# A change to a kernel

A Trainium2 kernel in raw Bass. Each change is traced through the code before it is run; then its result is given, and at the end why.

## The inputs

From the reference program:

~~~python
D_MODEL = 1024
BATCH = 1
SEQ = 1024
DEPTH = 1
M_WIDTH = D_MODEL // 2
M_HEADS = 4
M_HEAD_DIM = M_WIDTH // M_HEADS
M_CHUNK = 64
M_CONV = 4
N_WIDTH = D_MODEL - M_WIDTH
N_HEADS = 8
N_KV_GROUPS = 2
N_HEAD_DIM = N_WIDTH // N_HEADS
KV_WIDTH = N_KV_GROUPS * N_HEAD_DIM
CMP_BLOCK = 32
CMP_STRIDE = 16
CMP_HIDDEN = 2 * N_HEAD_DIM
SLC_BLOCK = 64
SLC_TOPK = 16
WINDOW = 512
NSA_Q_BLOCK = 32
ROPE_THETA = 10000.0
MOE_GROUPS = 4
EXPERTS_PER_GROUP = 8
N_EXPERTS = MOE_GROUPS * EXPERTS_PER_GROUP
TOP_K_IN_GROUP = 2
EXPERT_FF = D_MODEL // 2
MOE_ROW_BLOCK = 128
RMS_EPS = 1e-6
IN_WIDTHS = (M_WIDTH, M_WIDTH, M_WIDTH, M_WIDTH, M_HEADS, M_HEADS, N_WIDTH, KV_WIDTH, KV_WIDTH, KV_WIDTH, KV_WIDTH, KV_WIDTH, KV_WIDTH, 3 * N_HEADS)
IN_WIDTH = sum(IN_WIDTHS)
kernel_name = 'hybrid_mlstm_nsa_hmoe_block'
~~~

The reference program's inputs, by name, type and shape:

~~~text
x: float32 [1, 1024, 1024]
c: float32 [1, 1024]
positions: int32 [1, 1024]
ada_w: float32 [1, 1024, 6144]
ada_b: float32 [1, 6144]
norm_mix_pre: float32 [1, 1024]
norm_mix_post: float32 [1, 1024]
norm_ffn_pre: float32 [1, 1024]
norm_ffn_post: float32 [1, 1024]
w_in: float32 [1, 1024, 3360]
mlstm_conv_w: float32 [1, 4, 1024]
mlstm_gate_b: float32 [1, 8]
mlstm_head_norm: float32 [1, 512]
cmp_pe_k: float32 [1, 32, 64]
cmp_w1_k: float32 [1, 2048, 128]
cmp_w2_k: float32 [1, 128, 64]
cmp_pe_v: float32 [1, 32, 64]
cmp_w1_v: float32 [1, 2048, 128]
cmp_w2_v: float32 [1, 128, 64]
w_out: float32 [1, 1024, 1024]
router_grp_w: float32 [1, 1024, 4]
router_grp_b: float32 [1, 4]
router_exp_w: float32 [1, 1024, 32]
router_exp_b: float32 [1, 32]
expert_w1: float32 [1, 32, 1024, 512]
expert_w3: float32 [1, 32, 1024, 512]
expert_w2: float32 [1, 32, 512, 1024]
~~~

## The kernel

This version passes the check below. Parts that the changes do not touch are left out, as marked.

~~~python
from contextlib import ExitStack
import numpy as np
import concourse.bass as bass
from concourse import mybir
F32 = mybir.dt.float32
I32 = mybir.dt.int32
BF16 = mybir.dt.bfloat16
ALU = mybir.AluOpType
ACT = mybir.ActivationFunctionType
AX = mybir.AxisListType
P = 128
S = D = 1024
NT = S // P
KT = D // P
CH = S // 512
HD = 64
# ... lines 17 to 22 left out
NE = 32
# ... lines 24 to 28 left out
COS, SIN = 8192, 9216
CONV = 10240
MKT = 12294
# ... lines 32 to 34 left out
QT = RING0 + 8192
KSL, KWN, KCT = QT + 4096, QT + 5120, QT + 6144
VV = QT + 8224
MQT = VV + 2048
YM = MQT + 4096
SMALL = YM + 4096
WORDS = 53200
MH_SCALE = float(np.float32(P ** -0.5))
TWO_PI = 2 * np.pi
PI2_MID = float(np.round((TWO_PI - 6.28125) * 2 ** 21) / 2 ** 21)
PI2 = (6.28125, PI2_MID, TWO_PI - 6.28125 - PI2_MID)
# ... lines 46 to 53 stand in the diff
TWICE = ORDER.index(3)
assert ORDER[TWICE + 1] == NE
CAP_STEPS = (7, 14, 27)
# ... lines 57 to 61 left out
STEP_ROWS = [rows_of(place) for place in ORDER]
# ... lines 63 to 65 left out
    first, last = [], []
# ... lines 67 to 85 left out
OVER_FILLS = [[16 * fills[j] for j in slots] for slots in OVER_SLOT]
# ... lines 87 to 92 stand in the diff
    jobs += [("tok", t) for t in range(NT)] + [("kwn", c) for c in range(CH)] + ["gT"]
    for j in range(4):
        jobs += [("q", j, c) for c in range(CH)] + [("ada", 4)] * (j == 2)
    jobs += ["gcol", ("ada", 5)] + [(n, c) for n in ("kc", "ksl", "vc") for c in range(CH)] + [("ada", 6)]
    for j in range(4):
        jobs += [("mq", j, c) for c in range(CH)] + [("ada", 6 + j)] * (j > 0)
    for j in range(4):
        jobs += [("mk", j, c) for c in range(CH)] + [("ada", 10 + j)] * (j < 2)
    jobs += [("chid", 0), ("chid", 1), "kcmp", "vcmp"]
    jobs += [("mv", t) for t in range(NT)]
    jobs += [("S", 0), ("kr", 0)]
    for c in range(NT):
# ... lines 105 to 117 stand in the diff
    w_out = d["w_out"].rearrange("(k p) n -> p k n", p=P)
# ... lines 119 to 133 left out
IT_KWN, IT_NQ, IT_KC, IT_MQ, IT_MK, IT_MV, IT_MO = 4, 6, 7, 10, 12, 16, 19
# ... lines 135 to 141 stand in the diff
            return ctx.enter_context(nc.semaphore(name))
        arena = ctx.enter_context(nc.sbuf_tensor("arena", [P, WORDS], F32))
        ps = ctx.enter_context(nc.psum_tensor("ps", [P, 8, 512], F32))
        def view(at, *shape, parts=P):
            n = int(np.prod(shape))
            v = arena[0:parts, at:at + n]
            if len(shape) == 2:
                v = v.rearrange("p (a b) -> p a b", b=shape[1])
            if len(shape) == 3:
                v = v.rearrange("p (a b c) -> p a b c", b=shape[1], c=shape[2])
            return v
        small = [SMALL]
        def tiny(*shape, parts=P, dt=F32):
            at = small[0]
            small[0] += int(np.prod(shape))
            assert small[0] <= WORDS
            v = view(at, *shape, parts=parts)
            return v if dt is F32 else v.bitcast(dt)
# ... lines 160 to 164 left out
        ring = [view(RING0, KT, 512), view(RING0 + 4096, KT, 512), view(RING2, KT, 512)]
# ... lines 166 to 170 left out
        xn = view(XN, NT, D)
# ... lines 172 to 192 left out
        ident_b = tiny(P // 2).bitcast(BF16)
# ... lines 194 to 197 left out
        mod = tiny(48)
        scale1, shift1, scale2, shift2 = (tiny(KT) for _ in range(4))
# ... lines 200 to 216 left out
        eps_col = tiny(1)
# ... lines 218 to 232 left out
        d_old = nc.dram_tensor("d_old", (32, 1), F32).ap()
# ... lines 234 to 240 stand in the diff
        silu_c, ada_summed = sem("silu_c"), sem("ada_summed")
# ... lines 242 to 262 left out
        probs_T = [[view(MKT + 5120 + 512 * (2 * i + g), 512) for g in range(2)] for i in range(2)]
        out_T = [view(MKT + 7168 + 512 * k, 512) for k in range(2)]
        scaled = [view(KCT + 512 + 512 * k, 8, HD) for k in range(2)]
        mask_s, mask_w = view(10240, S), view(10240 + S, 640)
        ones_sq = view(MKT + 9472, P)
# ... lines 268 to 277 stand in the diff
        iota_b, iota128 = view(MKT + 10604, NB), view(MKT + 10476, P)
        iota32, iota8, iota4 = view(MKT + 10388, NE), view(MKT + 10420, 8), view(MKT + 10428, 4)
        iota8m, iota4m = view(MKT + 10432, 8), view(MKT + 10440, 4)
        iota_o = view(MKT + 10340, NOV)
        tile_no = view(MKT + 10460, 2 * NT)
        key_bias, pos_id = view(MKT + 10664, NE), view(MKT + 10700, 1)
        lane_hot = view(RING0, NT * P).bitcast(BF16).rearrange("p (n l) -> p n l", l=P)
# ... lines 285 to 292 stand in the diff
        row_f64, row_f32 = tiny(CAP_STEPS[2] - CAP_STEPS[0]), tiny(NE - CAP_STEPS[2] + CAP_STEPS[1] - CAP_STEPS[0])
# ... lines 294 to 309 left out
        rank, slot, far = (route(NT, NE) for _ in range(3))
# ... lines 311 to 315 left out
        key, place, shrink, cap, excess, over, over_inc, base, jump, ones32, own = (route(NE) for _ in range(11))
# ... lines 317 to 345 left out
        d_x2 = nc.dram_tensor("d_x2", (S, D), F32).ap()
        scale_f, shift_f = view(QT + 8192, KT), view(QT + 8200, KT)
        d_mod = nc.dram_tensor("d_mod", (4, D), F32).ap()
        d_xn = nc.dram_tensor("d_xn", (2 * S, D), F32).ap()
        d_y = nc.dram_tensor("d_y", (2 * S, D), F32).ap()
        scores_ready, row_max, probs_ready = sem("scores_ready"), sem("row_max"), sem("probs_ready")
        turn_done, turned_read = [[sem(f"{n}{g}") for g in range(2)] for n in ("turn_done", "turned_read")]
        pv_done, out_copied, heads_done = sem("pv_done"), sem("out_copied"), sem("heads_done")
# ... lines 354 to 361 stand in the diff
        x2_stored, x2_in = [sem(f"x2_stored{i}") for i in range(2)], [sem(f"x2_in{t}") for t in range(NT)]
# ... lines 363 to 370 left out
        mod_hop = sem("mod_hop")
# ... lines 372 to 378 stand in the diff
            return [0] if kind == "c" else list(range(max(0, t - 4) if kind == "w" else 0, t + 1))
# ... lines 380 to 444 left out
        def evacuate_turned(eng, copy, e, g):
            q = TURN[e[1:]]
            eng.wait_ge(turn_done[g], TURNED_AT[(e[1:], g)])
            if q >= 2:
                eng.wait_ge(pv_done, q - 1)
            copy(probs_T[q % 2][g], ps[:, 4 + g, :]).then_inc(turned_read[g], 1)
        def turned_at(k, rows):
# ... lines 452 to 470 stand in the diff
            ring_slot.append(slot_)
            ring_total[slot_] += 16 * len(pieces)
            ring_want.append(ring_total[slot_])
        def end_stage(eng, k):
            eng.drain().then_inc(stage_end[k], 1)
            eng.wait_ge(stage_end[k], 4)
        def chain(eng, step):
            count = [0]
            def link(ins):
                count[0] += 1
                ins.then_inc(step, 1)
                eng.wait_ge(step, count[0])
# ... lines 483 to 488 left out
        def _(sp):
            rows = [(0, "ada_b"), (48, "norm_mix_pre"), (56, "norm_mix_post"), (64, "norm_ffn_pre"),
                    (72, "norm_ffn_post"), (80, "c"), (88, "mlstm_head_norm")]
            for at_row, name in rows:
                src = d[name].rearrange("(r p) -> r p", p=P)
                sp.dma_start(vec[at_row:at_row + src.shape[0], :], src).then_inc(vec_in, 16)
            sp.dma_start(vec[92:124, :], d["mlstm_conv_w"].rearrange("j (r p) -> (j r) p", p=P)).then_inc(vec_in, 16)
            def load_ring(i):
                was, j = ring_before[i], ring_slot[i]
                if was in ada_of and ada_of[was] < 4:
                    sp.wait_ge(psum_ready, JOB[("adam", ada_of[was])] + 1)
                elif was in ada_of:
                    sp.wait_ge(ada_summed, ada_of[was] - 3)
                elif was is not None:
                    sp.wait_ge(psum_ready, JOB[last_job[was]] + 1)
                for col, part, src in ITEMS[i][1]:
                    if i == IT_CMP:
                        dst = view(RING2 + col, 16, P)
                    else:
                        dst = ring[j][:, :, col:col + src.shape[2]]
# ... lines 509 to 515 stand in the diff
                for a, n in enumerate("kv"):
                    src = d["cmp_pe_" + n].rearrange("(j o) d -> o d j", o=2)
                    for o in range(2):
                        sp.dma_start(pairs_kv[a][o * HD:(o + 1) * HD, S:S + 16], src[o]).then_inc(const_in, 16)
            sp.dma_start(w2c[:, 0, :], d["cmp_w2_k"]).then_inc(const_in, 16)
            sp.dma_start(w2c[:, 1, :], d["cmp_w2_v"]).then_inc(const_in, 16)
            sp.dma_start(gate_b, d["mlstm_gate_b"].broadcast_to([P, 8])).then_inc(const_in, 16)
            sp.dma_start(freq, d["rope_cols"]).then_inc(const_in, 16)
            sp.dma_start(pos_i, d["positions"].broadcast_to([P, S])).then_inc(const_in, 16)
            for i in range(5, IT_WOUT):
                load_ring(i)
            sp.wait_ge(psum_ready, JOB[("chid", 1)] + 1)
# ... lines 528 to 530 left out
            sp.dma_start(a_old, d_old.rearrange("r a -> a r").broadcast_to([P, 32])).then_inc(decay_in, 16)
# ... lines 532 to 548 left out
            def load_weight(j, n, e):
                src = d[f"expert_w{n}"][bass.ds(e, 1)]
                if n == 2:
                    sp.dma_start(w_down[j], src.rearrange("a (k p) n -> p (a k) n", p=P)).then_inc(w_in[j], 16)
                else:
                    sp.dma_start(w_up[j], src.rearrange("a (p k) n -> p (a k) n", p=P)).then_inc(w_in[j], 16)
            def load_static(v):
                n, q = LOADS[v]
                load_weight(SLOT_OF[LOADS[v]], n, PINNED[ORDER[q]])
# ... lines 558 to 566 left out
            for i, row in enumerate((gm_row, gf_row)):
# ... lines 568 to 596 stand in the diff
                n, q = LOADS[v]
                place = ORDER[q]
                e = sp.value_load(expert_at[place:place + 1, 0:1], min_val=0, max_val=NE - 1)
# ... lines 600 to 619 left out
            def load_residual(t):
                sp.dma_start(x2_back[t], d_x2[t * P:(t + 1) * P, :]).then_inc(x2_in[t], 16)
# ... lines 622 to 626 left out
            sp.wait_ge(y_stored[(NQ + 1) % 2], 16 * (sp_blocks // 2) + STORES[NQ + 1] - 8 * NE)
# ... lines 628 to 634 stand in the diff
                sp.wait_ge(g_done, t + 1)
# ... lines 636 to 638 left out
        def _(pool):
# ... lines 640 to 670 left out
            pool.wait_ge(psum_ready, JOB[("mv", NT - 1)] + 1)
# ... lines 672 to 678 left out
            nc.gpsimd.affine_select(out=mask_w[:, 0:P], in_=mask_w[:, 0:P], compare_op=ALU.is_gt, fill=NEG, base=0,
                                    pattern=[[1, P]], channel_multiplier=-1).then_inc(masks_in, 1)
            end_stage(pool, "C")
            link(nc.gpsimd.memset(ones_sq, 1.0))
            link(nc.gpsimd.memset(ones_b, 1.0))
            link(nc.gpsimd.memset(lower, 0.0))
            link(nc.gpsimd.affine_select(out=lower, in_=lower, compare_op=ALU.is_gt, fill=-1.0, base=0,
                                         pattern=[[1, P]], channel_multiplier=-1))
            for v_, n_, b_ in ((iota32, NE, 0), (iota8, 8, 0), (iota4, 4, 0), (iota8m, 8, -64), (iota4m, 4, -64),
# ... lines 688 to 694 left out
            for n in range(2):
                pool.wait_ge(ring_in[n], ring_want[IT_WOUT + n])
# ... lines 697 to 703 stand in the diff
            def gather_rows(q):
                rows, place = STEP_ROWS[q], ORDER[q]
# ... lines 706 to 710 left out
            def scatter_rows(q):
                rows, place, y = STEP_ROWS[q], ORDER[q], yo[q % 2]
                pool.wait_ge(yo_ready, q + 1)
                for width in parts_of(rows):
                    if width == P:
                        to, at_, y = d_y, row_tok[:, place:place + 1], yo[q % 2]
                    elif width == 64:
                        to, y = d_y.rearrange("r (a n) -> (r a) n", a=2), yo[q % 2][:, 0:512]
                        at_ = row_64[:, place - CAP_STEPS[0]:place - CAP_STEPS[0] + 1]
                    else:
                        to, y = d_y.rearrange("r (a n) -> (r a) n", a=4), yo[q % 2][:, 512:768]
                        j = place - CAP_STEPS[0] if rows == 96 else place - CAP_STEPS[2] + CAP_STEPS[1] - CAP_STEPS[0]
                        at_ = row_32[:, j:j + 1]
# ... lines 724 to 755 left out
        def _(act):
            link = chain(act, act_step)
            was_read(act, "vec")
            nc.scalar.activation(sc_rep, cols[:, 80:88].unsqueeze(2).broadcast_to([P, KT, 32]), ACT.Silu).then_inc(silu_c, 1)
# ... lines 760 to 766 stand in the diff
                                         accum_out=sum_sq[:, t:t + 1]).then_inc(sq_done, 1)
                act.wait_ge(norm_ms, c + 1)
                nc.scalar.activation(rstd[:, 4 * c:4 * c + 4], rstd[:, 4 * c:4 * c + 4], ACT.Sqrt).then_inc(norm_sqrt, 1)
# ... lines 770 to 776 left out
            for k in ON_ACT:
                for c in range(CH):
                    was_read(act, ("hT", c, k))
                nc.scalar.activation(hT[:, k, :], hT[:, k, :], ACT.Identity, scale=scale1[:, k:k + 1],
                                     bias=mod[:, k:k + 1]).then_inc(hT_act, 1)
# ... lines 782 to 884 left out
            for c in range(NT):
# ... lines 886 to 905 left out
                nc.scalar.activation(rs4[:, c % 2, :], ssq4[:, c % 2, :], ACT.Sqrt, scale=1.0 / P,
                                     bias=eps_col).then_inc(h_sqrt, 1)
            act.drain().then_inc(stage_end["C"], 1)
            for e in EVENTS:
                if e[0] == "scores":
# ... lines 911 to 917 left out
                    else:
                        n = key_count(t, kind)
                        for g in range(2):
                            act.wait_ge(row_max, u + g + 1)
                            p_ = probs[kind][g][h][:, 0:n]
                            nc.scalar.activation(p_, p_, ACT.Exp, scale=-1.0, bias=nmax[:, (u + g) % 8:(u + g) % 8 + 1],
                                                 accum_out=sums[:, t % 2, "csw".index(kind), 2 * h + g:2 * h + g + 1])\
# ... lines 925 to 927 left out
                if e[0] == "out_copy":
# ... lines 929 to 932 left out
                    nc.scalar.copy(out_T["sw".index(kind)], ps[:, 6, :]).then_inc(out_copied, 1)
# ... lines 934 to 970 stand in the diff
# ... lines 971 to 998 left out
            for j, t in enumerate(BY_PRODUCT):
                for k in range(2):
# ... lines 1001 to 1007 stand in the diff
                    act.wait_ge(g_summed, t // 2 + 1)
                    j = BY_PRODUCT.index(t)
                    return ps[:, 2 * j:2 * j + 2, :].rearrange("p a b -> p (a b)")
# ... lines 1011 to 1013 left out
            for t in range(NT):
# ... lines 1015 to 1018 left out
                nc.scalar.activation(junk_g, sum_of(t), ACT.Square, accum_out=sum_g[:, t % 2:t % 2 + 1]).then_inc(g_sq, 1)
                act.wait_ge(g_sq, t + 1)
                nc.scalar.activation(rs_g[:, t % 2:t % 2 + 1], sum_g[:, t % 2:t % 2 + 1], ACT.Sqrt, scale=1.0 / D,
                                     bias=eps_col).then_inc(g_sqrt, 1)
        @block.tensor
        def _(pe):
            def last_of(ins):
                ins.then_inc(psum_ready, 1)
# ... lines 1027 to 1269 left out
            def e_turn(t):
                for n, y in enumerate((ym, yn)):
                    b = claim(pe, ("yT", t, n))
                    for k in range(4):
                        last = nc.tensor.transpose(b[:, P * k:P * k + P], y[:, t, P * k:P * k + P], ident)
                    last_of(last)
# ... lines 1276 to 1282 stand in the diff
            def e_logits(t):
                b = claim(pe, ("lg", t))
                for k in range(KT):
                    if k % 4 == 0:
                        was_read(pe, ("xT2", t, k // 4))
                    last = nc.tensor.matmul(b[:, 0:36], h2T[:, k, :], w_router[:, k, :], start=(k == 0), stop=(k == KT - 1))
                last_of(last)
            def e_shift():
                pe.wait_ge(const_in, 208)
                pe.wait_ge(router_scaled, 2)
                b = claim(pe, "shift")
# ... lines 1294 to 1323 stand in the diff
            nc.tensor.matmul(b[:, 0:256], lower, hv, start=True, stop=True)
            last_of(nc.tensor.matmul(b[:, 256:512], ones_b, hv, start=True, stop=True))
# ... lines 1326 to 1426 left out
                    over_block(i, s)
# ... lines 1428 to 1434 stand in the diff
                                                start=(k == 0), stop=(k == 1))
                last.then_inc(g_summed, 1)
        @block.vector
        def _(dve):
# ... lines 1439 to 1654 left out
            for n_event, e in enumerate(EVENTS):
# ... lines 1656 to 1690 left out
                if e[0] == "out_turn":
# ... lines 1692 to 1700 left out
                    for k in (1, 0):
                        V.tensor_tensor(scaled[k], ps[:, 4 + k, :].rearrange("p (a n) -> p a n", n=HD),
                                        rsum[:, 1 + k, :].unsqueeze(2).broadcast_to([P, 8, HD]), ALU.mult).then_inc(outs_read[k], 1)
# ... lines 1704 to 1716 left out
            for edge in (64.0, 96.0):
# ... lines 1718 to 1773 stand in the diff
                return v.unsqueeze(2).broadcast_to([P, NT, n])
            def first_hot(onehot, index, values, best, eq, scratch, n, io, iom):
# ... lines 1776 to 1787 left out
            V.tensor_tensor(e2, m2, m1, ALU.subtract).then_inc(exp_args, 1)
# ... lines 1789 to 1859 left out
            read(V.tensor_tensor(row_tok, b[:, NB:2 * NB], tile_part, ALU.add), "table")
# ... lines 1861 to 1970 left out
~~~

## The check

Each version is built for the chip and then run in the instruction-level simulator with its race detector on. The run must end, and the outputs must be finite and agree with the reference within bounds. A version can fail by a data race, a semaphore race, a deadlock, NaN or inf, wrong values, a read of memory that it has not written, or a refusal by the build. The simulator fills memory that was never written with NaN and refuses most reads of bytes that still belong to an earlier tile. The race detector takes semaphore waits and drains, with what follows from them, as order. Queue order serves between TensorE's matmuls and transposes, except in the row-tile case below; on another engine it does not order a compute instruction's write after an earlier compute instruction's read, whatever the distance. It also counts as data races, when nothing orders them, two engines on one PSUM bank and 32-partition quadrant, reads included; two matmuls from different row tiles of one tiling mode into one bank and quadrant; and two Pool instructions in which different Q7 cores both read or both write the same 16 partitions, the cores being counted from each operand's start partition. A wait on an engine's compute instruction covers its earlier compute instructions. Most reads of SBUF or PSUM bytes last written under another tensor's name are refused, padding included.

## Change 1, to the kernel above

~~~diff
--- before.py
+++ after.py
@@ -46,8 +46,14 @@
 PI_IN = 3.1415925
 ROUND = 1.5 * 2 ** 23
 XN = MQT
-SLOT = [0, 4096, 8192, QT, QT + 4096, MQT, YM, MKT, MKT + 4096, MKT + 8192]
+SLOT = [0, QT, QT + 4096, MQT, YM, 4096, 8192, MKT, MKT + 4096, MKT + 8192]
 NS = 10
+PAIRS = NT // 2
+BY_NORM = [t for i in range(PAIRS) for t in (2 * i + 1, 2 * i)]
+NTH = {t: n for n, t in enumerate(BY_NORM)}
+PRODUCTS = (1, 6, 7, 5, 2, 4, 3)
+def product_at(i, m):
+    return 7 * i + PRODUCTS.index(m) + 1
 PINNED = (0, 16, 31)
 ORDER = [0, 27, 1, 28, 2, 29, 14, 7, 30, 15, 8, 16, 3, 32, 17, 9, 18, 19, 4, 10, 20, 21, 5, 11, 22, 23, 12, 6, 24, 25, 13, 26, 31]
 NQ = len(ORDER)
@@ -87,6 +93,10 @@
 STORES = [0, 0]
 for rows in STEP_ROWS:
     STORES.append(STORES[-2] + 16 * len(parts_of(rows)))
+TURN_BANKS = (1, 2, 3)
+P_BANK = {6: 6, 4: 6, 7: 7, 5: 0, 3: 0}
+def product_bank(i, m):
+    return P_BANK[m] if m in P_BANK else 4 + i % 2
 def job_list():
     jobs = ["vec"] + [("hT", 0, k) for k in range(KT)] + [("adam", 0)] + [("hT", 1, k) for k in range(4)]
     jobs += [("adam", 1)] + [("hT", 1, k) for k in range(4, KT)] + [("adam", 2), ("adam", 3), "ada03"]
@@ -105,13 +115,20 @@
         jobs += [("mo", c)]
         jobs += [("S", c + 1)] * (c + 1 < NT) + [("kr", c + 1)] * (c + 2 < NT) + [("num", c, p) for p in range(2)]
         jobs += [("kv", c, p) for p in range(2) if c + 1 < NT] + [("int", c, p) for p in range(2)]
-    jobs += [("yT", 0, 0), ("yT", 0, 1)]
-    for t in range(NT):
-        before = [("xT2", t - 1, 0), ("xT2", t - 1, 1)] if t else []
-        jobs += [("yT", t + 1, n) for n in range(2) if t + 1 < NT]
-        jobs += [("out", t, 0)] + before + [("out", t, 1)] + [("lg", t - 1) if t else "shift"]
-    jobs += [("xT2", NT - 1, 0), ("xT2", NT - 1, 1), ("lg", NT - 1), "rank", "table"]
-    return {n: i for i, n in enumerate(jobs)}
+    n_before = len(jobs)
+    jobs += [("yT", t, n) for t in range(2) for n in range(2)] + ["shift"]
+    for i in range(PAIRS + 1):
+        for t in (2 * i - 1, 2 * i - 2) if i else ():
+            jobs += [("xT2", t, 0), ("xT2", t, 1), ("lg", t)]
+        if i + 1 < PAIRS:
+            jobs += [("yT", t, n) for t in (2 * i + 2, 2 * i + 3) for n in range(2)]
+    jobs += ["rank", "table"]
+    place, used = {}, [0] * 8
+    for i, n in enumerate(jobs):
+        b = i % 8 if i < n_before else TURN_BANKS[(i - n_before) % len(TURN_BANKS)]
+        place[n] = (b, used[b])
+        used[b] += 1
+    return {n: i for i, n in enumerate(jobs)}, place
 def ring_items(d):
     w_in = d["w_in"].rearrange("(k p) n -> p k n", p=P)
     ada = d["ada_w"].rearrange("(k p) n -> p k n", p=P)
@@ -135,7 +152,7 @@
 IT_ADA = {0: 0, 1: 1, 2: 2, 3: 3, 4: 5, 5: 8, 6: 9, 7: 11, 8: 13, 9: 14, 10: 15, 11: 17}
 IT_CMP, IT_WOUT = 18, 20
 def build(nc, d, out):
-    JOB = job_list()
+    JOB, PLACE = job_list()
     ITEMS = ring_items(d)
     with ExitStack() as ctx:
         def sem(name):
@@ -234,7 +251,7 @@
         psum_ready = sem("psum_ready")
         bank_read = [sem(f"bank_read{i}") for i in range(8)]
         ring_in = [sem(f"ring_in{i}") for i in range(3)]
-        vec_in, x_in, const_in = sem("vec_in"), [sem(f"x_in{t}") for t in range(NT)], sem("const_in")
+        vec_in, tile_in, const_in = sem("vec_in"), [sem(f"tile_in{t}") for t in range(NT)], sem("const_in")
         pool_const, masks_in = sem("pool_const"), sem("masks_in")
         sq_done, norm_ms, norm_sqrt, xn_done = sem("sq_done"), sem("norm_ms"), sem("norm_sqrt"), sem("xn_done")
         mod_ready = sem("mod_ready")
@@ -268,10 +285,15 @@
         lower, ones_b = (view(MKT + 9600 + 64 * i, P // 2).bitcast(BF16) for i in range(2))
         E0 = MKT
         xt = [view(E0 + D * i, D) for i in range(2)]
-        yT = [view(E0 + D * (2 + i), KT, P) for i in range(2)]
-        y_row, junk_e = view(E0 + 4 * D, D), view(E0 + 5 * D, D)
-        xn2 = [view(E0 + D * (6 + i), D) for i in range(2)]
-        h2T = view(E0 + 8 * D, KT, P)
+        yT = [view(E0 + D * (2 + i), KT, P) for i in range(4)]
+        y_row = [view(E0 + D * (6 + i), D) for i in range(2)]
+        xn2 = [view(6656, D), view(E0 + 8704, D)]
+        h2T = view(5632, KT, P)
+        junk_e = view(7680, 512)
+        s1, s2, s4 = (view(4096 + 512 * i, 4, P) for i in range(3))
+        t1 = [view(COS + 512 * k, 512) for k in range(4)]
+        t2 = [view(at_, 512) for at_ in (E0 + 8192, MKT + 10702, MKT + 11214, MKT + 11726)]
+        t4 = [view(10240 + 512 * k, 512) for k in range(4)]
         logits = view(MKT + 9728, NT, 36)
         w_router = view(MKT + 10016, KT, 36)
         b_router = view(MKT + 10304, 36)
@@ -285,8 +307,8 @@
         tok_hot = view(RING0 + 2 * NT * P, 2 * NT * NB).bitcast(BF16).rearrange("p (n a b) -> p n a b", a=2, b=NB)
         pair_cmp = view(RING0, NE, NE)
         gm_row, gf_row = view(VV, D), view(VV + D, D)
-        ys, y_base, rs_y, xs_, rs_x = tiny(2), tiny(1), tiny(1), tiny(1), tiny(2)
-        w_shift = view(E0 + 7 * D, KT, 36)
+        ys, y_base, rs_y, xs_, rs_x = tiny(2, 2), tiny(2), tiny(2), tiny(2), tiny(2)
+        w_shift = view(6656, KT, 36)
         gates2 = tiny(2, NT)
         row_tok = tiny(NB, dt=I32)
         row_f = tiny(NB)
@@ -354,8 +376,10 @@
         out_turned, outs_read = sem("out_turned"), [sem(f"outs_read{k}") for k in range(2)]
         wout_scaled, xt_in = sem("wout_scaled"), [sem(f"xt_in{i}") for i in range(2)]
         rows_in, router_scaled, x2_half = sem("rows_in"), sem("router_scaled"), sem("x2_half")
-        y_sq, y_sqrt, x2_done = sem("y_sq"), sem("y_sqrt"), sem("x2_done")
-        x_sq, x_sqrt, xn2_done = sem("x_sq"), sem("x_sqrt"), sem("xn2_done")
+        y_sqrt, x2_done = sem("y_sqrt"), sem("x2_done")
+        x_sqrt, xn2_done = sem("x_sqrt"), sem("xn2_done")
+        p_done, p1_out, u_done, c_done = sem("p_done"), sem("p1_out"), sem("u_done"), sem("c_done")
+        s_ready, t_ready, t4_ready = sem("s_ready"), sem("t_ready"), sem("t4_ready")
         xn_stored = [sem(f"xn_stored{i}") for i in range(2)]
         exp_args, exps_done, hots_ready, slots_hot, toks_hot = sem("exp_args"), sem("exps_done"), sem("hots_ready"), sem("slots_hot"), sem("toks_hot")
         w_in = [sem(f"w_in{j}") for j in range(NS)]
@@ -372,7 +396,6 @@
         stage_f = sem("stage_f")
         idx_seen, store_seen = sem("idx_seen"), sem("store_seen")
         row_f_ready, parts_in, parts_ready = sem("row_f_ready"), sem("parts_in"), sem("parts_ready")
-        y_in = [sem(f"y_in{i}") for i in range(NT)]
         g_scaled, g_added, g_sq, g_sqrt, g_done = (sem(n) for n in ("g_scaled", "g_added", "g_sq", "g_sqrt", "g_done"))
         out_stored, g_normed, g_summed, gate_diag = sem("out_stored"), sem("g_normed"), sem("g_summed"), sem("gate_diag")
         def key_blocks(t, kind):
@@ -452,19 +475,19 @@
             per = 4 if rows > 64 else 8
             return ps[:, k // per, rows * (k % per):rows * (k % per) + rows]
         def bank(name):
-            return ps[:, JOB[name] % 8, :]
+            return ps[:, PLACE[name][0], :]
         def claim(eng, name):
-            j = JOB[name]
-            if j >= 8:
-                eng.wait_ge(bank_read[j % 8], j // 8)
+            b, n = PLACE[name]
+            if n:
+                eng.wait_ge(bank_read[b], n)
             return bank(name)
         def ready(eng, name):
             eng.wait_ge(psum_ready, JOB[name] + 1)
             return bank(name)
         def read(ins, name):
-            ins.then_inc(bank_read[JOB[name] % 8], 1)
+            ins.then_inc(bank_read[PLACE[name][0]], 1)
         def was_read(eng, name):
-            eng.wait_ge(bank_read[JOB[name] % 8], JOB[name] // 8 + 1)
+            eng.wait_ge(bank_read[PLACE[name][0]], PLACE[name][1] + 1)
         ring_total, ring_want, ring_slot, ring_before = [0, 0, 0], [], [], []
         for i, (slot_, pieces) in enumerate(ITEMS):
             ring_before.append(max([n for n in range(i) if ring_slot[n] == slot_], default=None))
@@ -509,7 +532,7 @@
                     with nc.allow_non_contiguous_dma(reason="gate weights are 8 and 24 columns"):
                         sp.dma_start(dst, src).then_inc(ring_in[j], 16)
             for t in range(NT):
-                sp.dma_start(xn[:, t, :], d["x"][t * P:(t + 1) * P, :]).then_inc(x_in[t], 16)
+                sp.dma_start(xn[:, t, :], d["x"][t * P:(t + 1) * P, :]).then_inc(tile_in[t], 16)
             for i in range(5):
                 load_ring(i)
             with nc.allow_non_contiguous_dma(reason="small gate weights and columns, once"):
@@ -568,29 +591,37 @@
                 sp.dma_start(row, d_mod[2 + i:3 + i, :].broadcast_to([P, D])).then_inc(rows_in, 16)
             for t in range(2):
                 sp.dma_start(xt[t], d["x"][t * P:(t + 1) * P, :]).then_inc(xt_in[t], 16)
-            for v in range(5):
+            for v in range(3):
                 load_static(v)
-            for t in range(NT):
-                sp.wait_ge(x2_done, t + 1)
-                sp.dma_start(d_x2[t * P:(t + 1) * P, :], xt[t % 2]).then_inc(x2_stored[t % 2], 16)
-                sp.wait_ge(xn2_done, t + 1)
-                sp.dma_start(d_xn.rearrange("(k s) n -> s k n", k=2)[t * P:(t + 1) * P],
-                             xn2[t % 2].unsqueeze(1).broadcast_to([P, 2, D])).then_inc(xn_stored[t % 2], 16)
-                if t + 2 < NT:
-                    sp.wait_ge(x2_stored[t % 2], 16 * (t // 2) + 16)
+            for i in range(PAIRS):
+                tiles = (2 * i + 1, 2 * i)
+                for t in tiles:
+                    sp.wait_ge(x2_done, NTH[t] + 1)
+                    sp.dma_start(d_x2[t * P:(t + 1) * P, :], xt[t % 2]).then_inc(x2_stored[t % 2], 16)
+                if i == PAIRS - 1:
+                    sp.wait_ge(p_done, 7 * PAIRS)
+                    load_static(6)
+                for t in tiles:
+                    sp.wait_ge(xn2_done, NTH[t] + 1)
+                    sp.dma_start(d_xn.rearrange("(k s) n -> s k n", k=2)[t * P:(t + 1) * P],
+                                 xn2[t % 2].unsqueeze(1).broadcast_to([P, 2, D])).then_inc(xn_stored[t % 2], 16)
+                for t in tiles if i + 1 < PAIRS else ():
+                    sp.wait_ge(x2_stored[t % 2], 16 * i + 16)
                     sp.wait_ge(psum_ready, JOB[("xT2", t, 1)] + 1)
                     sp.dma_start(xt[t % 2], d["x"][(t + 2) * P:(t + 3) * P, :]).then_inc(xt_in[t % 2], 16)
-                if t == NT - 2:
+                if i == PAIRS - 2:
                     sp.wait_ge(psum_ready, JOB[("yT", NT - 1, 1)] + 1)
-                    load_static(5)
-                    load_static(6)
-            sp.wait_ge(psum_ready, JOB[("xT2", NT - 1, 1)] + 1)
+                    load_static(3)
+                    load_static(4)
             for s in range(2):
-                sp.wait_ge(x2_stored[s], 16 * NT // 2)
+                sp.wait_ge(x2_stored[s], 16 * PAIRS)
+            load_static(8)
+            sp.wait_ge(psum_ready, JOB[("xT2", 2 * PAIRS - 2, 1)] + 1)
             load_static(7)
+            sp.wait_ge(psum_ready, JOB[("lg", 2 * PAIRS - 2)] + 1)
             for s in range(2):
-                sp.wait_ge(xn_stored[s], 16 * NT // 2)
-            load_static(8)
+                sp.wait_ge(xn_stored[s], 16 * PAIRS)
+            load_static(5)
             sp.wait_ge(stage_end["E"], 4)
             sp.wait_ge(table_ready, 1)
             for v in range(NS - 1, len(LOADS)):
@@ -628,7 +659,7 @@
             sp.sem_inc(store_seen, 1)
             for t in range(NT):
                 for k, y in enumerate((y1, y2)):
-                    sp.dma_start(y[t], d_y[(k * NT + t) * P:(k * NT + t + 1) * P, :]).then_inc(y_in[t], 16)
+                    sp.dma_start(y[t], d_y[(k * NT + t) * P:(k * NT + t + 1) * P, :]).then_inc(tile_in[t], 16)
                 if t >= 2:
                     load_residual(t)
             for t in range(NT):
@@ -697,7 +728,19 @@
                 for k in range(4):
                     w = ring[n][:, k, :]
                     nc.gpsimd.tensor_scalar(w, w, cols[:, 88 + k:89 + k], None, ALU.mult).then_inc(wout_scaled, 1)
+            pool.wait_ge(wout_scaled, 8)
+            for k in range(4):
+                nc.gpsimd.tensor_tensor(t1[k], ring[1][:, k, :], ring[0][:, k, :], ALU.subtract).then_inc(t_ready, 1)
+            for k in range(4):
+                pool.wait_ge(t_ready, k + 1)
+                nc.gpsimd.tensor_tensor(t2[k], ring[1][:, 4 + k, :], t1[k], ALU.subtract).then_inc(t_ready, 1)
+            for k in range(4):
+                w = ring[1][:, k, :]
+                nc.gpsimd.tensor_tensor(w, ring[1][:, 4 + k, :], w, ALU.subtract).then_inc(t_ready, 1)
             end_stage(pool, "D")
+            for k in range(4):
+                pool.wait_ge(t_ready, 4 + k + 1)
+                nc.gpsimd.tensor_tensor(t4[k], ring[0][:, 4 + k, :], t2[k], ALU.subtract).then_inc(t4_ready, 1)
             for s in range(2):
                 pool.wait_ge(xn_stored[s], 16 * NT // 2)
             end_stage(pool, "E")
@@ -760,7 +803,7 @@
             nc.scalar.activation(sc_col, cols[:, 80:88], ACT.Silu).then_inc(silu_c, 1)
             for c in range(CH):
                 for t in range(4 * c, 4 * c + 4):
-                    act.wait_ge(x_in[t], 16)
+                    act.wait_ge(tile_in[t], 16)
                     if t >= 2:
                         act.wait_ge(sq_done, t - 1)
                     nc.scalar.activation(junk[:, t % 2, :], xn[:, t, :], ACT.Square,
@@ -934,37 +977,60 @@
             act.drain().then_inc(stage_end["D"], 1)
             def e_turned(t):
                 b = ready(act, ("yT", t, 0))
-                if t >= 2:
-                    act.wait_ge(psum_ready, JOB[("out", t - 2, 1)] + 1)
-                read(nc.scalar.copy(yT[t % 2][:, 0:4, :], b.rearrange("p (k n) -> p k n", n=P)), ("yT", t, 0))
+                if t >= 4:
+                    act.wait_ge(p_done, 7 * (t // 2 - 1))
+                read(nc.scalar.copy(yT[t % 4][:, 0:4, :], b.rearrange("p (k n) -> p k n", n=P)), ("yT", t, 0))
             def e_router(t):
                 b = ready(act, ("xT2", t, 0))
-                if t >= 1:
-                    act.wait_ge(psum_ready, JOB[("lg", t - 1)] + 1)
+                if NTH[t]:
+                    act.wait_ge(psum_ready, JOB[("lg", BY_NORM[NTH[t] - 1])] + 1)
                 last = nc.scalar.copy(h2T[:, 0:4, :], b.rearrange("p (k n) -> p k n", n=P))
                 read(last, ("xT2", t, 0))
+            def keep_first(i):
+                act.wait_ge(p_done, product_at(i, 1))
+                if i:
+                    act.wait_ge(x2_done, 2 * i)
+                nc.scalar.copy(y_row[0][:, 512:1024], ps[:, product_bank(i, 1), :]).then_inc(p1_out, 1)
+            def square(src, t, n):
+                link(nc.scalar.activation(junk_e, src, ACT.Square, accum_out=ys[:, t % 2, n:n + 1]))
+            def row_norm(t, n):
+                o = t % 2
+                link(nc.scalar.activation(y_base[:, o:o + 1], ys[:, o, 1 - n:2 - n], ACT.Identity, scale=1.0 / D, bias=eps_col))
+                nc.scalar.activation(rs_y[:, o:o + 1], ys[:, o, n:n + 1], ACT.Sqrt, scale=1.0 / D,
+                                     bias=y_base[:, o:o + 1]).then_inc(y_sqrt, 1)
+            def square_x(t):
+                act.wait_ge(x2_done, NTH[t] + 1)
+                if t >= 2:
+                    act.wait_ge(x_sqrt, NTH[t] - 1)
+                    act.wait_ge(xn_stored[t % 2], 16 * (t // 2))
+                link(nc.scalar.activation(xn2[t % 2], xt[t % 2], ACT.Square, accum_out=xs_[:, t % 2:t % 2 + 1]))
+                nc.scalar.activation(rs_x[:, t % 2:t % 2 + 1], xs_[:, t % 2:t % 2 + 1], ACT.Sqrt, scale=1.0 / D, bias=eps_col).then_inc(x_sqrt, 1)
             e_turned(0)
-            for t in range(NT):
-                if t + 1 < NT:
-                    e_turned(t + 1)
-                if t:
-                    act.wait_ge(x2_done, t)
-                    act.wait_ge(x_sq, t)
-                for n in range(2):
-                    b = ready(act, ("out", t, n))
-                    nc.scalar.activation(junk_e[:, 512 * n:512 * n + 512], b, ACT.Square, accum_out=ys[:, n:n + 1]).then_inc(y_sq, 1)
-                    act.wait_ge(y_sq, 2 * t + n + 1)
-                    if n == 0:
-                        link(nc.scalar.activation(y_base, ys[:, 0:1], ACT.Identity, scale=1.0 / D, bias=eps_col))
-                        if t:
-                            e_router(t - 1)
-                nc.scalar.activation(rs_y, ys[:, 1:2], ACT.Sqrt, scale=1.0 / D, bias=y_base).then_inc(y_sqrt, 1)
-                act.wait_ge(x2_done, t + 1)
-                nc.scalar.activation(junk_e, xt[t % 2], ACT.Square, accum_out=xs_).then_inc(x_sq, 1)
-                if t == NT - 1:
-                    e_router(t)
-                act.wait_ge(x_sq, t + 1)
-                nc.scalar.activation(rs_x[:, t % 2:t % 2 + 1], xs_, ACT.Sqrt, scale=1.0 / D, bias=eps_col).then_inc(x_sqrt, 1)
+            e_turned(1)
+            for i in range(PAIRS):
+                a, b = 2 * i, 2 * i + 1
+                keep_first(i)
+                if i:
+                    e_router(b - 2)
+                    e_router(a - 2)
+                act.wait_ge(c_done, 3 * i + 1)
+                square(y_row[1][:, 512:1024], b, 1)
+                if i + 1 < PAIRS:
+                    e_turned(a + 2)
+                act.wait_ge(p_done, product_at(i, 2))
+                square(ps[:, product_bank(i, 2), :], a, 0)
+                if i + 1 < PAIRS:
+                    e_turned(b + 2)
+                act.wait_ge(c_done, 3 * i + 2)
+                square(y_row[1][:, 0:512], b, 0)
+                row_norm(b, 0)
+                act.wait_ge(c_done, 3 * i + 3)
+                square(y_row[0][:, 512:1024], a, 1)
+                row_norm(a, 1)
+                square_x(b)
+                square_x(a)
+            e_router(NT - 1)
+            e_router(NT - 2)
             act.wait_ge(exp_args, 1)
             nc.scalar.activation(dg, dg, ACT.Exp).then_inc(exps_done, 1)
             nc.scalar.activation(e2, e2, ACT.Exp).then_inc(exps_done, 1)
@@ -1001,7 +1067,7 @@
                     nc.scalar.activation(diag_g[:, j, k, :], ident, ACT.Copy, scale=gates2[:, k, t:t + 1]).then_inc(gate_diag, 1)
             act.drain().then_inc(stage_f, 1)
             def scale_first(t):
-                act.wait_ge(y_in[t], 32)
+                act.wait_ge(tile_in[t], 48)
                 nc.scalar.activation(y1[t], y1[t], ACT.Copy, scale=gates2[:, 0, t:t + 1]).then_inc(g_scaled, 1)
             def sum_of(t):
                 if t in BY_PRODUCT:
@@ -1276,7 +1342,7 @@
             def e_turn_x(t):
                 for n in range(2):
                     b = claim(pe, ("xT2", t, n))
-                    pe.wait_ge((x2_half, x2_done)[n], t + 1)
+                    pe.wait_ge((x2_half, x2_done)[n], NTH[t] + 1)
                     for k in range(4):
                         last = nc.tensor.transpose(b[:, P * k:P * k + P], xt[t % 2][:, P * (4 * n + k):P * (4 * n + k) + P], ident)
                     last_of(last)
@@ -1294,30 +1360,73 @@
                 for k in range(KT):
                     last = nc.tensor.matmul(b[:, 0:36], ones_sq, w_shift[:, k, :], start=(k == 0), stop=(k == KT - 1))
                 last_of(last)
+            def e_product(i, m):
+                a, c = yT[2 * (i % 2)], yT[2 * (i % 2) + 1]
+                low, high = slice(0, 4), slice(4, 8)
+                left, right = {1: (a[:, low], ring[0][:, low]), 2: (a[:, high], ring[0][:, high]), 3: (s4, ring[1][:, high]),
+                               4: (c[:, high], t4), 5: (s1, t1), 6: (s2, t2), 7: (c[:, low], ring[1][:, low])}[m]
+                if m == 1:
+                    was_read(pe, ("yT", 2 * i, 0))
+                    if i >= 2:
+                        pe.wait_ge(x2_done, 2 * (i - 1))
+                if m == 2:
+                    was_read(pe, ("yT", 2 * i, 1))
+                    pe.wait_ge(p1_out, i + 1)
+                if m == 3:
+                    pe.wait_ge(s_ready, 4 * i + 4)
+                    pe.wait_ge(c_done, 3 * i + 1)
+                if m == 4:
+                    was_read(pe, ("yT", 2 * i + 1, 1))
+                    pe.wait_ge(u_done, 2 * i + 1)
+                    pe.wait_ge(t4_ready, 4)
+                if m == 5:
+                    pe.wait_ge(s_ready, 4 * i + 1)
+                    if i:
+                        pe.wait_ge(c_done, 3 * i)
+                if m == 6:
+                    pe.wait_ge(s_ready, 4 * i + 2)
+                    if i:
+                        pe.wait_ge(c_done, 3 * i - 1)
+                if m == 7:
+                    pe.wait_ge(s_ready, 4 * i + 3)
+                    if i:
+                        pe.wait_ge(u_done, 2 * i)
+                b = ps[:, product_bank(i, m), :]
+                for k in range(4):
+                    rhs = right[k] if isinstance(right, list) else right[:, k, :]
+                    last = nc.tensor.matmul(b, left[:, k, :], rhs, start=(k == 0 and m != 2), stop=(k == 3),
+                                            skip_group_check=(m == 2))
+                last.then_inc(p_done, 1)
             pe.wait_ge(heads_done, NT - 1)
             pe.wait_ge(out_copied, 2 * NT)
             e_turn(0)
             pe.wait_ge(stage_end["D"], 4)
-            pe.wait_ge(wout_scaled, 8)
-            for t in range(NT):
-                if t + 1 < NT:
-                    e_turn(t + 1)
-                for n in range(2):
-                    was_read(pe, ("yT", t, n))
-                for n in range(2):
-                    b = claim(pe, ("out", t, n))
-                    w = ring[n]
-                    for k in range(KT):
-                        last = nc.tensor.matmul(b, yT[t % 2][:, k, :], w[:, k, :], start=(k == 0), stop=(k == KT - 1))
-                    last_of(last)
-                    if t and n == 0:
-                        e_turn_x(t - 1)
-                    if t and n == 1:
-                        e_logits(t - 1)
-                    if t == 0 and n == 1:
-                        e_shift()
-            e_turn_x(NT - 1)
-            e_logits(NT - 1)
+            e_turn(1)
+            e_shift()
+            for i in range(PAIRS + 1):
+                if i < PAIRS:
+                    e_product(i, 1)
+                    e_product(i, 6)
+                if i:
+                    e_turn_x(2 * i - 1)
+                if i < PAIRS:
+                    e_product(i, 7)
+                if i:
+                    e_logits(2 * i - 1)
+                    e_turn_x(2 * i - 2)
+                if i < PAIRS:
+                    e_product(i, 5)
+                if i:
+                    e_logits(2 * i - 2)
+                if i + 1 < PAIRS:
+                    e_turn(2 * i + 2)
+                if i < PAIRS:
+                    e_product(i, 2)
+                if i + 1 < PAIRS:
+                    e_turn(2 * i + 3)
+                if i < PAIRS:
+                    e_product(i, 4)
+                    e_product(i, 3)
             pe.wait_ge(hots_ready, 1)
             b = claim(pe, "rank")
             hv = hots.rearrange("p t e -> p (t e)")
@@ -1428,7 +1537,7 @@
             pe.drain().then_inc(stage_f, 1)
             pe.wait_ge(gate_diag, 8)
             for j, t in enumerate(BY_PRODUCT):
-                pe.wait_ge(y_in[t], 32)
+                pe.wait_ge(tile_in[t], 48)
                 for n in range(2):
                     for k, y in enumerate((y1, y2)):
                         last = nc.tensor.matmul(ps[:, 2 * j + n, :], diag_g[:, j, k, :], y[t][:, 512 * n:512 * n + 512],
@@ -1718,56 +1827,106 @@
                 link(V.scalar_tensor_tensor(part_of_4, pos_id, edge, part_of_4, ALU.is_ge, ALU.add))
             def e_turned(t):
                 b = ready(dve, ("yT", t, 1))
-                if t >= 2:
-                    dve.wait_ge(psum_ready, JOB[("out", t - 2, 1)] + 1)
-                read(V.tensor_copy(yT[t % 2][:, 4:8, :], b.rearrange("p (k n) -> p k n", n=P)), ("yT", t, 1))
+                if t >= 4:
+                    dve.wait_ge(p_done, 7 * (t // 2 - 1))
+                read(V.tensor_copy(yT[t % 4][:, 4:8, :], b.rearrange("p (k n) -> p k n", n=P)), ("yT", t, 1))
             def e_router(t):
                 b = ready(dve, ("xT2", t, 1))
-                if t >= 1:
-                    dve.wait_ge(psum_ready, JOB[("lg", t - 1)] + 1)
+                if NTH[t]:
+                    dve.wait_ge(psum_ready, JOB[("lg", BY_NORM[NTH[t] - 1])] + 1)
                 last = V.tensor_copy(h2T[:, 4:8, :], b.rearrange("p (k n) -> p k n", n=P))
                 read(last, ("xT2", t, 1))
             def e_logits(t):
                 b = ready(dve, ("lg", t))
                 read(V.scalar_tensor_tensor(logits[:, t, :], b[:, 0:36], rs_x[:, t % 2:t % 2 + 1], b_router, ALU.mult, ALU.add), ("lg", t))
-            e_turned(0)
-            dve.wait_ge(const_in, 208)
-            V.tensor_tensor(w_shift, w_router, mod[:, 24:32].unsqueeze(2).broadcast_to([P, KT, 36]), ALU.mult).then_inc(router_scaled, 1)
-            dve.wait_ge(router_scaled, 1)
-            V.tensor_tensor(w_router, w_router, scale2.unsqueeze(2).broadcast_to([P, KT, 36]), ALU.mult).then_inc(router_scaled, 1)
-            dve.wait_ge(rows_in, 32)
-            for t in range(NT):
-                if t + 1 < NT:
-                    e_turned(t + 1)
-                if t:
-                    e_router(t - 1)
-                dve.wait_ge(y_sqrt, t + 1)
-                link(V.reciprocal(rs_y, rs_y))
+            def left_sums(i):
+                a, c = yT[2 * (i % 2)], yT[2 * (i % 2) + 1]
+                for t in (2 * i, 2 * i + 1):
+                    was_read(dve, ("yT", t, 0))
+                was_read(dve, ("yT", 2 * i + 1, 1))
+                if i:
+                    dve.wait_ge(p_done, product_at(i - 1, 5))
+                V.tensor_tensor(s1, c[:, 0:4], c[:, 4:8], ALU.add).then_inc(s_ready, 1)
+                dve.wait_ge(s_ready, 4 * i + 1)
+                V.tensor_tensor(s2, s1, a[:, 0:4], ALU.subtract).then_inc(s_ready, 1)
+                V.tensor_tensor(c[:, 0:4], a[:, 0:4], c[:, 0:4], ALU.subtract).then_inc(s_ready, 1)
+            def last_left_sum(i):
+                dve.wait_ge(s_ready, 4 * i + 3)
+                was_read(dve, ("yT", 2 * i, 1))
+                if i:
+                    dve.wait_ge(p_done, product_at(i - 1, 3))
+                V.tensor_tensor(s4, yT[2 * (i % 2)][:, 4:8], s2, ALU.subtract).then_inc(s_ready, 1)
+            def product(i, m):
+                dve.wait_ge(p_done, product_at(i, m))
+                return ps[:, product_bank(i, m), :]
+            def add_x(t):
+                y, o = y_row[t % 2], t % 2
+                dve.wait_ge(y_sqrt, NTH[t] + 1)
+                link(V.reciprocal(rs_y[:, o:o + 1], rs_y[:, o:o + 1]))
                 for n in range(2):
                     half = slice(512 * n, 512 * n + 512)
-                    read(V.scalar_tensor_tensor(y_row[:, half], ready(dve, ("out", t, n)), rs_y, gm_row[:, half],
-                                                ALU.mult, ALU.mult), ("out", t, n))
+                    src = y[:, half] if t % 2 or n else ps[:, product_bank(t // 2, 2), :]
+                    link(V.scalar_tensor_tensor(y[:, half], src, rs_y[:, o:o + 1], gm_row[:, half], ALU.mult, ALU.mult))
                 dve.wait_ge(xt_in[t % 2], 16 * (t // 2) + 16)
                 for n in range(2):
                     half = slice(512 * n, 512 * n + 512)
-                    was_read(dve, ("out", t, n))
-                    V.tensor_tensor(xt[t % 2][:, half], xt[t % 2][:, half], y_row[:, half], ALU.add).then_inc((x2_half, x2_done)[n], 1)
-                if t == NT - 1:
-                    e_router(t)
-                if t == 0:
-                    b = ready(dve, "shift")
-                    read(V.tensor_tensor(b_router, b[:, 0:36], b_router, ALU.add), "shift")
-                    was_read(dve, "shift")
-                dve.wait_ge(x_sqrt, t + 1)
+                    V.tensor_tensor(xt[t % 2][:, half], xt[t % 2][:, half], y[:, half], ALU.add).then_inc((x2_half, x2_done)[n], 1)
+            def normed_x(t):
+                dve.wait_ge(x_sqrt, NTH[t] + 1)
                 rs = rs_x[:, t % 2:t % 2 + 1]
                 link(V.reciprocal(rs, rs))
                 if t >= 2:
                     dve.wait_ge(xn_stored[t % 2], 16 * (t // 2))
                 V.tensor_scalar(xn2[t % 2], xt[t % 2], rs, None, ALU.mult).then_inc(xn2_done, 1)
-                if t:
-                    e_logits(t - 1)
+            e_turned(0)
+            e_turned(1)
+            left_sums(0)
+            last_left_sum(0)
+            dve.wait_ge(const_in, 208)
+            V.tensor_tensor(w_shift, w_router, mod[:, 24:32].unsqueeze(2).broadcast_to([P, KT, 36]), ALU.mult).then_inc(router_scaled, 1)
+            dve.wait_ge(router_scaled, 1)
+            V.tensor_tensor(w_router, w_router, scale2.unsqueeze(2).broadcast_to([P, KT, 36]), ALU.mult).then_inc(router_scaled, 1)
+            b = ready(dve, "shift")
+            read(V.tensor_tensor(b_router, b[:, 0:36], b_router, ALU.add), "shift")
+            was_read(dve, "shift")
+            dve.wait_ge(rows_in, 32)
+            for i in range(PAIRS):
+                a, b = 2 * i, 2 * i + 1
+                u2, u3 = y_row[0][:, 512:1024], y_row[1][:, 0:512]
+                dve.wait_ge(p1_out, i + 1)
+                V.tensor_tensor(u2, product(i, 6), u2, ALU.add).then_inc(u_done, 1)
+                if i:
+                    e_router(b - 2)
+                    e_logits(b - 2)
+                dve.wait_ge(u_done, 2 * i + 1)
+                V.tensor_tensor(u3, product(i, 7), u2, ALU.add).then_inc(u_done, 1)
+                if i:
+                    e_router(a - 2)
+                dve.wait_ge(u_done, 2 * i + 2)
+                V.tensor_tensor(y_row[1][:, 512:1024], product(i, 5), u3, ALU.add).then_inc(c_done, 1)
+                if i:
+                    e_logits(a - 2)
+                if i + 1 < PAIRS:
+                    e_turned(a + 2)
+                    e_turned(b + 2)
+                    left_sums(i + 1)
+                dve.wait_ge(c_done, 3 * i + 1)
+                V.tensor_tensor(u3, product(i, 4), u3, ALU.add).then_inc(c_done, 1)
+                dve.wait_ge(c_done, 3 * i + 2)
+                add_x(b)
+                V.tensor_tensor(u2, product(i, 3), u2, ALU.add).then_inc(c_done, 1)
+                dve.wait_ge(c_done, 3 * i + 3)
+                add_x(a)
+                if i + 1 < PAIRS:
+                    last_left_sum(i + 1)
+                normed_x(b)
+                normed_x(a)
+            e_router(NT - 1)
             e_logits(NT - 1)
+            e_router(NT - 2)
+            e_logits(NT - 2)
             was_read(dve, ("lg", NT - 1))
+            was_read(dve, ("lg", NT - 2))
             lg = logits[:, :, 0:4]
             le = logits[:, :, 4:36].rearrange("p t (g e) -> p t g e", g=4)
             def over_last(v, n):
~~~

### Trace

1. Hunks in order.
- SLOT is permuted: slots 0..9 are now 0, QT, QT+4096, MQT, YM, 4096, 8192, MKT, MKT+4096, MKT+8192. PAIRS=4, BY_NORM=1,0,3,2,5,4,7,6, NTH and PRODUCTS are new.
- TURN_BANKS 1,2,3 and P_BANK are new; job_list drops the "out" jobs and returns PLACE.
- x_in and y_in merge into tile_in.
- Stage E buffers: four yT, two y_row, xn2, h2T, junk_e, s1/s2/s4, t1/t2/t4, w_shift.
- Semaphores p_done, p1_out, u_done, c_done, s_ready, t_ready, t4_ready are new.
- SP stores and static loads are reordered.
- Pool forms t1, t2, w, t4. ACT, PE and DVE stage E loops are rewritten as a seven-product Winograd scheme.

2. Algebra. Let A1,A2 be the halves of a, C1,C2 of c, and B11=ring0 low, B21=ring0 high, B12=ring1 low, B22=ring1 high. Pool gives t1=B12−B11, t2=B22−t1, ring1 low becomes B22−B12, t4=B21−t2. DVE gives s1=C1+C2, s2=s1−A1, c low becomes A1−C1, s4=A2−s2. Products are P1=A1B11, P2=A2B21 added onto P1's bank, P3=s4B22, P4=C2t4, P5=s1t1, P6=s2t2, P7=(A1−C1)(B22−B12). u2=P1+P6; u3=u2+P7; c22=u3+P5; c21=u3+P4; c12=u2+P5+P3 by Winograd. The code adds `product(i, 3), u2` after what? u2 is y_row[0] high =P1+P6, and P5 is not added by DVE. P5 and P3 share bank 0 by P_BANK; m=3 starts with k==0, so P3 would overwrite P5 unless start is suppressed. The flag is `start=(k == 0 and m != 2)`, true for m=3.

3. Is P5 then missing from c12? c12 should be A1B12+A2B22. Expand P1+P6+P3 with s4=A2−C1−C2+A1: P6=(C1+C2−A1)(B22−B12+B11). P3=(A1+A2−C1−C2)B22. Sum: A1B11 +(C1+C2)(B22−B12+B11) −A1B22+A1B12−A1B11 +A1B22+A2B22−(C1+C2)B22 = A1B12+A2B22 +(C1+C2)(B11−B12). The leftover is −P5, so P5 must be added. `V.tensor_tensor(y_row[1][:, 512:1024], product(i, 5), u3, ALU.add)` writes c22 alone, and u2 gets only P6 and P3. Unless P3 accumulates on P5 in bank 0.

4. Does anything make it accumulate? For m=3, `P_BANK = {..., 5: 0, 3: 0}` shares the bank and `pe.wait_ge(c_done, 3 * i + 1)` waits until DVE read P5, exactly what accumulation on bank 0 would need too. For P4 and P6 in bank 6: P4 must not include P6's extra, since c21 = u3+P4 with u3 already holding P6; start true there is right up to sign. For m=3 the k=0 matmul has start true.5. A number tests this: take C1=1, B11=1, all else 0. Then s1=1, s2=1, s4=−1, t1=−1, t2=1, P6=1, P5=−1, P3=−1·B22=0, P1=0. u2=1 and the final a-tile right half is 1, while A1B12+A2B22=0. c22=u3+P5=1−1=0 is right, and c21=u3+P4=1 equals C1B11, right. So only the right half of even tiles errs, by exactly −P5, if bank 0 is restarted by product 3.

6. Is bank 0 restarted? `start=(k == 0 and m != 2)` for m=3, k=0 is True, and `skip_group_check=(m == 2)` is set for product 2 alone. The Trainium skill's PSUM page says that a first matmul with the flag clears the bank's bits and overwrites. P5 is therefore lost. By contrast product 2 has no start, sits in bank 4+i%2 with product 1, and adds A1B11+A2B21: c11 is right. P5's only reader is the c22 line, after which no other line carries it into u2.

7. Could an earlier failure stop the run? Deadlock: PE order 1,6,7,5,2,4,3 matches PRODUCTS, so product_at(0,6)=2 and product_at(0,3)=7; i=1 begins at 8. For i=0, product 1 waits only the yT read; ACT keep_first posts p1_out=1; DVE makes u_done 1 and 2, c_done=1. Product 2 waits p1_out 1, product 4 waits u_done 1 and t4_ready 4, product 3 waits s_ready 4 and c_done 1. ACT waits c_done 1, then takes e_turned(2), needing PE e_turn(2), issued before product 2. DVE e_turned(3) needs e_turn(3), issued after product 2, whose p1_out came earlier. No cycle. At i=3 there are no further turns and p_done reaches 28.

8. Turn banks: jobs cycle 1,2,3, disjoint from product banks 0,4,5,6,7. PE's e_turn(0) runs before stage_end D, in banks 1 and 2; claim waits bank_read, and the attention events' last use of those banks rests partly on lines left out, with `heads_done` and `out_copied` waited. Job order: for i=1, xT2(1), lg(1), xT2(0), lg(0), yT(4), yT(5). PE issues turn_x(1), logits(1), turn_x(0), logits(0), turns 4 and 5: same order.

9. Buffer aliasing. yT are MKT+2048..6144, y_row to 8192, t2[0] 8192..8704, xn2[1] 8704..9728, and logits start at 9728: disjoint. w_shift at 6656 shares xn2[0] (288 words); the shift matmul is read and b_router is finished before tile 0's norm on DVE, and ACT's xn2 write in square_x follows x2_done, which follows DVE's wait on shift. junk_e 7680..8192 touches xn2[0]'s end exactly, no overlap. h2T 5632..6656 meets s4 at 5120..5632, no overlap.

10. Reuse: keep_first writes y_row[0] high after x2_done 2i, so DVE's earlier reads are finished. c low is overwritten by s_ready 4i+3 while product 7 waits for it; DVE reads it first in s1, and the s_ready 4i+1 wait orders that. yT(4) into slot 0 waits p_done 7 for t=4 (7·(2−1)), the end of pair 0.

11. SP: load_static(6) at 8192 waits p_done 28, so t1 and t4 are dead; slot 8 (y_row, yT 2 and 3) waits the last x2 stores; slot 7 waits xT2 of tile 6 and xn2_done; slot 5 waits lg and both xn stores. tile_in: stage A reaches 16, then y loads bring 48; the wait 48 needs all, and the y loads come far after the x waits. Pool operands are SBUF only, and t_ready is counted in program order with only Pool waiting.

12. Weighing: no race or cycle appears in the printed lines. Certain on every schedule is that c12 = u2+P3 lacks P5, so x2 for tiles 0, 2, 4 and 6 is wrong in columns 512..1023 before normalisation, which also alters rs_y and the router. Values stay finite. The forecast is wrong values.

Verdict before the run: it gives wrong values (chance of passing: 5 in 100).

### Result

The version produced NaN or inf.

~~~text
NonfiniteError: arena has 39 nan elements, 0.238037109375%
~~~

## Trying a fix

The message names 39 NaN elements and their share, 0.238 percent, so the operand has 16384 elements, 128 by 128. `xn2[1]`, moved to `view(E0 + 8704, D)`, ends at MKT+9728 and covers `ones_sq` (9472), `lower` (9600) and `ones_b` (9664). Before, it lay at E0+7168. The rank matmul reads `lower` as bf16 after the normalised rows overwrote it; low halves of fp32 words decode as NaN about once in 256, some 32 of 8192, which fits 39. A repair must leave the constants intact when the matmuls read them. Only 512 words are left beneath them after `t2[0]`, enough for `s4`; `junk_e` can use the idle `y_row[0][:, 0:512]`, which frees room for `xn2[1]` below 8192. Behind it stands the lost P5 of steps 3 to 6: product 3 must accumulate in bank 0.

~~~diff
--- before.py
+++ after.py
@@ -288,8 +288,8 @@
         yT = [view(E0 + D * (2 + i), KT, P) for i in range(4)]
         y_row = [view(E0 + D * (6 + i), D) for i in range(2)]
-        xn2 = [view(6656, D), view(E0 + 8704, D)]
-        h2T = view(5632, KT, P)
-        junk_e = view(7680, 512)
-        s1, s2, s4 = (view(4096 + 512 * i, 4, P) for i in range(3))
+        xn2 = [view(6144, D), view(7168, D)]
+        h2T = view(5120, KT, P)
+        junk_e = y_row[0][:, 0:512]
+        s1, s2, s4 = (view(at_, 4, P) for at_ in (4096, 4608, E0 + 8704))
         t1 = [view(COS + 512 * k, 512) for k in range(4)]
         t2 = [view(at_, 512) for at_ in (E0 + 8192, MKT + 10702, MKT + 11214, MKT + 11726)]
@@ -1395,6 +1395,6 @@
                 for k in range(4):
                     rhs = right[k] if isinstance(right, list) else right[:, k, :]
-                    last = nc.tensor.matmul(b, left[:, k, :], rhs, start=(k == 0 and m != 2), stop=(k == 3),
-                                            skip_group_check=(m == 2))
+                    last = nc.tensor.matmul(b, left[:, k, :], rhs, start=(k == 0 and m not in (2, 3)), stop=(k == 3),
+                                            skip_group_check=(m in (2, 3)))
                 last.then_inc(p_done, 1)
             pe.wait_ge(heads_done, NT - 1)
~~~

The constants keep their bytes, and `s4` ends at MKT+9216. ACT writes the junk only after `x2_done` reaches 2i, and DVE overwrites it only after `y_sqrt`, so the alias is ordered both ways. `xn2[1]` lies in slot 5, whose load waits for both stores. Product 3 adds onto P5 after `c_done` shows it read, as product 2 does onto product 1. The remaining risk is left-out users of the moved words and a later fault that the NaN hid. Chance of passing: 84 in 100.

The patched version passed the check.

The run confirms the new placement and the accumulating product 3 together, neither alone; the patched version was not run on a chip. Both faults are cured, and no wait and no part of the change is given up. "Only 512 words are left" is false: `t2[0]` ends at MKT+8704 and `ones_sq` starts at MKT+9472, so 768 are. P5 could instead be added into `u2` by DVE.

## Why change 1 failed

Addresses placed by hand in one arena protect nothing: whoever writes last owns the bytes, and Pool's fill in stage D came first. A chip would multiply by the same wrong bytes and corrupt the routing ranks (not run). Before the change `h2T` was the highest moved buffer and ended at MKT+9216. For P5, a matmul with the start flag overwrites the elements that it writes; a product that is to be added onto an earlier one in its PSUM bank needs the flag off.

The trace in hindsight. Step 9 went wrong. It wrote "xn2[1] 8704..9728, and logits start at 9728: disjoint", comparing only the moved buffers and the next printed view. The unmoved line `lower, ones_b = (view(MKT + 9600 + 64 * i, P // 2)` stands in the same hunk and lies inside that range, as does `ones_sq`. The printed use of `ones_sq`, in `e_shift`, ends before the first odd-tile write, but the rank matmuls at the end read the other two.

Step 12's "Values stay finite" is therefore false.

Steps 2 to 6 found a second, real fault, and the algebra recounts correctly. The patched version mends it with `start=(k == 0 and m not in (2, 3))`; no run showed it by itself, since the NaN was reported before any output comparison.

To carry over. When a change moves a hand-placed buffer, compare its full word range with every view that stays in place and holds needed bytes at some time while the buffer is in use, constants included, and not only with the other moved buffers.
